# A change to a kernel

A Trainium2 kernel in Tile. Each change is traced through the code before it is run; then its result is given, and at the end why.

## The inputs

From the reference program:

~~~python
D_MODEL = 1024
BATCH = 1
SEQ = 1024
DEPTH = 1
DEC_BATCH = 1
DEC_SEQ = 64
PAST_LEN = 1024
CHUNK = 64
EPS = 1e-6
N_BRANCH = 3
POOL_WINDOWS = (2, 4, 8, 16)
POOL_GROUPS = 4
POOL_GW = D_MODEL // 8
D_A = POOL_GROUPS * POOL_GW
POOL_HIST = 16 - 1
SGU_LEN = 128
SGU_GROUPS = 4
D_B = D_MODEL // 2
SGU_GW = D_B // SGU_GROUPS
GLA_HEADS = 4
GLA_DK = D_MODEL // 2 // GLA_HEADS
GLA_DV = D_MODEL // GLA_HEADS
D_CK = GLA_HEADS * GLA_DK
D_CV = GLA_HEADS * GLA_DV
GLA_RANK = 16
GLA_NORMALIZER = 16.0
GLA_BLOCK = CHUNK // 4
SPLIT_SIZES = (D_A, D_A, D_B, D_B, D_B, D_CK, D_CK, D_CV, D_CV, GLA_RANK, N_BRANCH * D_MODEL)
D_IN = 2 * D_A + 3 * D_B + 2 * D_CK + 2 * D_CV + GLA_RANK + N_BRANCH * D_MODEL
kernel_name = "hybrid_pool_sgu_gla_streaming_step"
_drawn_inputs = setup_inputs
def setup_inputs(seed: int = 0) -> dict:
    key = jax.random.key(seed)
    ks = jax.random.split(key, 26)
    nrm = lambda k, shape, s: jax.random.normal(k, shape, jnp.float32) * s
    D = D_MODEL
    return {
        "x_prompt": nrm(ks[0], (BATCH, SEQ, D), 1.0),
        "x_sample": nrm(ks[1], (DEC_BATCH, DEC_SEQ, D), 1.0),
        "state_pool": nrm(ks[2], (DEPTH, DEC_BATCH, POOL_HIST, D_A), 1.0),
        "state_gla": nrm(ks[3], (DEPTH, DEC_BATCH, GLA_HEADS, GLA_DK, GLA_DV), 1.0),
        "c_prompt": nrm(ks[4], (BATCH, D), 1.0),
        "c_sample": nrm(ks[5], (DEC_BATCH, D), 1.0),
        "ada_w": nrm(ks[6], (DEPTH, D, 3 * D), 0.3 * D ** -0.5),
        "ada_b": nrm(ks[7], (DEPTH, 3 * D), 0.1),
        "pre_norm_g": 1.0 + nrm(ks[8], (DEPTH, D), 0.05),
        "post_norm_g": 1.0 + nrm(ks[9], (DEPTH, D), 0.05),
        "w_in": nrm(ks[10], (DEPTH, D, D_IN), D ** -0.5),
        "pool_w": nrm(ks[11], (DEPTH, POOL_GROUPS, POOL_GW, POOL_GW), POOL_GW ** -0.5),
        "pool_scale": 1.0 + nrm(ks[12], (DEPTH, D_A), 0.1),
        "sgu_norm_g": 1.0 + nrm(ks[13], (DEPTH, D_B), 0.05),
        "sgu_w": nrm(ks[14], (DEPTH, SGU_GROUPS, SGU_LEN, SGU_LEN), SGU_LEN ** -0.5),
        "sgu_b": 1.0 + nrm(ks[15], (DEPTH, SGU_GROUPS, SGU_LEN), 0.1),
        "gla_wa2": nrm(ks[16], (DEPTH, GLA_RANK, D_CK), GLA_RANK ** -0.5),
        "gla_ba": nrm(ks[17], (DEPTH, D_CK), 0.1),
        "gla_norm_g": 1.0 + nrm(ks[18], (DEPTH, GLA_DV), 0.05),
        "w_oa": nrm(ks[19], (DEPTH, D_A, D), D_A ** -0.5),
        "w_ob": nrm(ks[20], (DEPTH, D_B, D), D_B ** -0.5),
        "w_oc": nrm(ks[21], (DEPTH, D_CV, D), D_CV ** -0.5),
        "w_out": nrm(ks[22], (DEPTH, D, D), D ** -0.5),
    }
def setup_inputs(seed=0):
    import zlib
    import numpy as np
    out = dict(_drawn_inputs(seed))
    spreads = {}
    factors = {'state_pool': 5.544,
     'post_norm_g': 5.346,
     'pool_scale': 5.594,
     'sgu_b': 5.31,
     'gla_norm_g': 8.0}
    for name, (base, spread) in spreads.items():
        noise = np.random.default_rng([zlib.crc32(name.encode()), seed]).standard_normal(out[name].shape)
        drawn = base * np.exp(spread * noise) if base else spread * noise
        out[name] = __import__('jax').numpy.asarray(drawn.astype(out[name].dtype))
    for name, factor in factors.items():
        out[name] = (out[name] * factor).astype(out[name].dtype)
    return out
~~~

## The kernel

This version passes the check below. Parts that the changes do not touch are left out, as marked.

~~~python
from collections import deque
from contextlib import ExitStack
from itertools import cycle
import concourse.bass as bass
import concourse.tile as tile
from concourse import mybir
from concourse._compat import with_exitstack
F32 = mybir.dt.float32
F32R = mybir.dt.float32r
BF16 = mybir.dt.bfloat16
U8 = mybir.dt.uint8
AF = mybir.ActivationFunctionType
ALU = mybir.AluOpType
AX = mybir.AxisListType
PSUM = bass.MemoryType.PSUM
P = 128
# ... lines 17 to 21 left out
PC = TH + SH
CH = PC // 2
# ... lines 24 to 27 left out
O_A, O_GA, O_U, O_VB, O_GB = 0, 512, 1024, 1536, 2048
O_Q, O_K, O_VC, O_GC, O_ZLR, O_GM = 2560, 3072, 3584, 4608, 5632, 5648
# ... lines 30 to 43 left out
PLAIN = ("B11", "B21")
PRODUCTS = ("B11", "T2", "B21", "T3", "T1", "T4", "B22")
# ... lines 46 to 53 left out
class InOrder:
    def __init__(self, tc, eng, cur):
        self._tc, self._eng, self._cur, self._last = tc, eng, cur, None
    def __getattr__(self, name):
        f = getattr(self._eng, name)
        def call(*args, **kw):
            if self._eng not in self._cur["chain"]:
# ... lines 61 to 101 left out
):
    nc = tc.nc
    cur = {"chain": (nc.tensor, nc.sync)}
    act, dve, pool, pe, sp = (
        InOrder(tc, e, cur) for e in (nc.scalar, nc.vector, nc.gpsimd, nc.tensor, nc.sync)
    )
    adaw, win, woa, wob, woc, wout = ada_w[0], w_in[0], w_oa[0], w_ob[0], w_oc[0], w_out[0]
    cpool = ctx.enter_context(tc.tile_pool(name="cpool", bufs=1))
    mpool = ctx.enter_context(tc.tile_pool(name="mpool", bufs=1))
    bpool = ctx.enter_context(tc.tile_pool(name="bpool", bufs=1))
    dpool = ctx.enter_context(tc.tile_pool(name="dpool", bufs=1, space=bass.MemoryType.DRAM))
    wstack = ExitStack()
    wpool = wstack.enter_context(tc.tile_pool(name="wpool", bufs=1, side="right"))
    hpool = ctx.enter_context(tc.tile_pool(name="hpool", bufs=1))
    psum = ctx.enter_context(tc.tile_pool(name="psum", bufs=1, space=PSUM))
    first = ExitStack()
    c1pool = first.enter_context(tc.tile_pool(name="c1pool", bufs=1))
    serial = [0]
    def nm(base):
        serial[0] += 1
        return f"{base}_{serial[0]}"
    def const(shape, dt, name):
        return cpool.tile(shape, dt, name=name, tag=name, bufs=1)
    def const1(shape, dt, name, bufs=1):
        return c1pool.tile(shape, dt, name=nm(name), tag=name, bufs=bufs)
    def dram(shape, name):
        return dpool.tile(shape, F32, name=name, tag=name, bufs=1)
    def stage(name, dt):
        return bpool.tile([P, BLK], dt, name=nm(name), tag="s", bufs=9)
    def blk(name, dt=F32):
        return cur["blk"](name, dt)
    def xslot(i, dt=F32):
        return bpool.tile([P, PC], dt, name=nm("x"), tag=f"x{i}", bufs=1)
    def slot(i, dt=F32):
        return (hpool if i < NH else cur["more"]).tile([P, PC], dt, name=nm("h"), tag=f"h{i}", bufs=1)
    def wslot(i, dt=F32):
        return cur["most"].tile([P, PC], dt, name=nm("w"), tag=f"w{i}", bufs=1)
    def taker(places, make=slot):
        it = iter(places)
        held = []
        def take(name, dt=F32R):
            held.append(next(it))
            return make(held[-1], dt)
        take.held = held
        return take
    def ring(places, make=xslot):
        return taker(cycle(places), make)
    cur["blk"] = ring(range(NX))
    latest = {}
    def behind():
        es = ExitStack()
        for i in latest.values():
            es.enter_context(tc.issue_after(i.ins))
        return es
    def ahead():
        return tc.high_priority(AHEAD) if cur["ahead"] else behind()
    roles = {}
    def role(name, dt=F32):
        return roles[name](name, dt)[:, 0:TH]
    def small(n):
        return mpool.tile([P, 8], F32, name=nm("sm"), tag="small", bufs=14)
    def scratch():
        return mpool.tile([P, 512], BF16, name=nm("scr"), tag="scr", bufs=1)
# ... lines 165 to 172 stand in the diff
    one = cf[:, 0:P]
    recip = cf[:, P : P + 64].rearrange("p (g w) -> p g w", g=4)
    ident = cf[:, P + 64 :]
    crows = blk("crows")[:16, 0:P]
    rows = blk("rows")[:46, 0:P]
    cols = const([P, 62], F32, "cols")
    def rows_in(*pairs):
        for dst, src in pairs:
            sp.dma_start(dst, src.rearrange("o (r c) -> (o r) c", c=P))
    rows_in((crows[0:8, :], c_prompt), (crows[8:16, :], c_sample))
    sp.dma_start(cf, cst_f32)
    nhalf = const([P, 8], F32, "nhalf")
    dve.memset(nhalf, -0.5)
    pscale = const([P, 4], F32, "pscale")
    glag = const([P, 2], F32, "glag")
    th_c = const([P, 16], F32, "th_c")
    ccv = const([P, 16], F32, "ccv")
    cc = const([P, KB, 4], F32, "cc")
    ccs = const([P, KB, 4], F32R, "ccs")
    pair = const([4, 2], F32, "pair")
    pool.memset(cc, 0.0)
    mod_a = const([P, KB, 2], F32, "mod_a")
    mod_b = const([P, KB, 2], F32, "mod_b")
    ada_col = cols[:, 0:24]
    preg_col = cols[:, 24:32]
    ba_col = cols[:, 42:46]
    def condition():
        ps = apsum()
        c = cols[:, 46:62]
        pe.transpose(ps[:, 0:16], crows, ident[0:16, 0:16])
        dve.tensor_copy(c, ps[:, 0:16])
        act.activation(th_c, c, AF.Tanh, scale=0.5)
        dve.scalar_tensor_tensor(ccv, th_c, 1.0, c, op0=ALU.add, op1=ALU.mult)
        dve.tensor_scalar(
            cc[:, :, 0:2], ccv.rearrange("p (s k) -> p k s", s=2), 0.5, None, op0=ALU.mult
        )
        dve.tensor_copy(ccs[:, :, 0:2], cc[:, :, 0:2])
        dve.tensor_sub(ccs[:, :, 2:4], cc[:, :, 0:2], ccs[:, :, 0:2].bitcast(F32))
# ... lines 211 to 221 left out
        ps = apsum()
# ... lines 223 to 233 left out
    z_v = [[dram([P, 4, 256], f"z_v{i}_{j}") for j in range(2)] for i in range(4)]
# ... lines 235 to 244 left out
    def put_later(dst, src):
        later.append([LATER, dst, src])
    def dma(dst, src):
        if cur.get("in order"):
# ... lines 249 to 252 left out
    def tick(steps=1):
        for e in later:
            e[0] -= steps
        while later and later[0][0] <= 0:
            _, dst, src = later.pop(0)
            dma(dst, src)
# ... lines 259 to 266 left out
    def x_load(*rows):
        for i in rows:
# ... lines 269 to 272 left out
            xs.append((xt, m))
# ... lines 274 to 287 left out
    def split(src, dst, hi_eng, lo_eng):
        hi, lo = dst
        if hi_eng is act:
            latest[hi_eng] = act.copy(hi, src)
# ... lines 292 to 294 left out
    places = {n: [] for n in PRODUCTS}
    Hb = {n: [None] * 4 for n in PRODUCTS}
# ... lines 297 to 299 left out
    def x_sample_t():
        xt = xs[0][0]
        ps = apsum()
# ... lines 303 to 308 left out
        act.copy(xst, ps.rearrange("p (k n) -> p k n", k=KB))
    xT = {}
    def x_transpose(k, p):
        ps = apsum() if k % 4 == 3 else spsum()[:, 0, :]
# ... lines 313 to 321 left out
        else:
            latest[act] = act.copy(t, ps)
    def x_blocks(j):
        t = []
        for k in (2 * j, 2 * j + 1):
            tt = []
            for p in range(2):
                q = blk("t")[:, 0:PC]
# ... lines 330 to 343 left out
                tt.append(q)
            t.append(tt)
        strassen_b(Hb, j, t[0], t[1], taker(H_PLACES[j]))
    def strassen_b(dst, j, b1, b2, alloc):
# ... lines 348 to 354 left out
        t1, t2, t3, t4 = (stage("T", F32)[:, 0:PC] for _ in range(4))
        put("B11", b11, act, dve)
        dve.tensor_sub(t1, b12, b11)
        dve.tensor_sub(t2, b22, t1)
        put("T2", t2, act, dve)
        put("T1", t1, act, dve if dst is Hb and j == 3 else pool)
        with behind() if dst is Hb and j == 3 else ExitStack():
            put("B21", b21, act, dve)
            pool.tensor_sub(t3, b22, b12)
            put("T3", t3, act, dve)
            pool.tensor_sub(t4, b21, t2)
            put("T4", t4, act, dve)
            put("B22", b22, act, pool)
    def ada_load(q):
        out = []
        for k in range(KB):
            w = (slot(10 + 8 * q + k) if q else stage("adaw", F32))[:, 0:512]
            out.append(w)
# ... lines 373 to 380 left out
    def ada_row(q, ks=range(KB)):
        if q not in accs:
            accs[q] = apsum()
        for k in ks:
# ... lines 385 to 389 left out
            act.copy(hi, w)
# ... lines 391 to 393 left out
    def ada_shift_scale(q):
        m = late("modrow")[0:4, :]
        act.copy(m, accs[q][0:4, :])
# ... lines 397 to 412 left out
    def ada_gate():
        for j in range(2):
            accs = [const1([P, 512], F32, "late", 4) for _ in range(2)]
# ... lines 416 to 455 left out
    def whl(name, tag):
        return wpool.tile(
            [P, 512], F32R, name=nm(name), tag=tag, bufs=NW
        )
    turn = [0]
    def w_split(src, nkk):
        hi = whl("hi", "whi")[:, 0 : nkk * P].rearrange("p (k c) -> p k c", c=P)
        lo = whl("lo", "wlo")[:, 0 : nkk * P].rearrange("p (k c) -> p k c", c=P)
        turn[0] += 1
        with ahead():
            act.copy(hi, src)
            (pool if turn[0] % 3 == 0 else dve).tensor_sub(lo, src, hi.bitcast(F32))
        return hi, lo
    def w_raw(src, c0, nkk):
        v = src.rearrange("(k two p) n -> two p k n", two=2, p=P)
        raw = []
        for j in range(2):
            r = wpool.tile([P, 4, UC], F32, name=nm("raw"), tag="wraw", bufs=NRAW)
            sp.dma_start(r[:, :nkk, :], v[j][:, :, c0 : c0 + UC])
            raw.append(r)
        return raw
    def s_unit(src, c0, Bb, nkk, post, off=0, raw=None, feed=None):
        if raw is None:
            with ahead():
                raw = w_raw(src, c0, nkk)
        def A(i, j):
            return raw[j][:, :nkk, i * P : (i + 1) * P]
        def sf(a, b, sub):
            t = wpool.tile([P, 4, P], F32, name=nm("sf"), tag="wsf", bufs=3)
            t = t[:, :nkk, :]
            with ahead():
                e = dve if src is woc else pool
                (e.tensor_sub if sub else e.tensor_add)(t, a, b)
            return t
        s1 = sf(A(1, 0), A(1, 1), False)
        s2 = sf(s1, A(0, 0), True)
        def step(ps, w, name, kk, first):
            hi, lo = w
            bh, bl = Bb[name][kk]
            kw = {"skip_group_check": not first}
            for c in range(2):
                o = ps[:, c, 0:CH]
                cs = slice(c * CH, (c + 1) * CH)
                pe.matmul(o, hi[:, kk, :], bh[:, cs], start=(first and kk == 0), stop=False, **kw)
                pe.matmul(o, hi[:, kk, :], bl[:, cs], start=False, stop=False, **kw)
            for c in range(2):
                cs = slice(c * CH, (c + 1) * CH)
                pe.matmul(
                    ps[:, c, 0:CH], lo[:, kk, :], bh[:, cs], start=False, stop=(kk == nkk - 1), **kw
                )
        def product(ps, w, name, first):
            w = w_split(w, nkk)
            for kk in range(nkk):
# ... lines 509 to 534 stand in the diff
        post(0, 0, c11)
# ... lines 536 to 560 stand in the diff
    eye_m = cm[:, 448 : 448 + P]
    up_m = cm[:, 448 + P : 448 + 2 * P]
    def late_consts():
        plw = lc["plw"] = late("plw").rearrange("p (g d) -> p g d", g=4)
        sgub = lc["sgub"] = late("sgub")
        wmT = lc["wmT"] = late("wmT").rearrange("p (g i) -> p g i", g=4)
        for i in range(2):
            mt = blk("mask")[:, 0 : NCM // 2]
            ms_ = slice(i * NCM // 2, (i + 1) * NCM // 2)
            sp.dma_start(mt, cst_mask[:, ms_])
            pool.tensor_copy(cm[:, ms_], mt)
        sp.dma_start(plw, pool_w[0].rearrange("g c d -> c g d"))
        sp.dma_start(
            sgub, sgu_b[0].rearrange("g i -> (g i)").unsqueeze(0).broadcast_to([P, 512])
        )
        dve.memset(wmT, 0.0)
        ps = apsum()
        wt = blk("sguw")
        sp.dma_start(
            wt[:, 0:512].rearrange("p (g j) -> p g j", g=4), sgu_w[0].rearrange("g i j -> i g j")
        )
        for g in range(4):
            pe.transpose(ps[:, g * P : (g + 1) * P], wt[:, g * P : (g + 1) * P], ident)
        dve.copy_predicated(
            wmT,
            up_m.unsqueeze(1).broadcast_to([P, 4, P]),
            ps.rearrange("p (g i) -> p g i", g=4),
        )
        ht = blk("hist")
        sp.dma_start(ht[:HIST, 0:512], state_pool[0, 0])
        ps = apsum()
        for g in range(4):
            pe.transpose(
                ps[:, g * HIST : (g + 1) * HIST],
                ht[:HIST, g * P : (g + 1) * P],
                ident[:HIST, :HIST],
            )
        dve.tensor_copy(hist_s, ps[:, 0 : 4 * HIST].rearrange("p (g t) -> p g t", g=4))
    def decay_in():
        wa2 = late("wa2", F32R)[0:96, :]
        w3 = blk("w3")
        for i in range(6):
            sp.dma_start(w3[16 * i : 16 * i + 16, 0:512], gla_wa2[0])
        wz = blk("wz")[:, 0:P].rearrange("p (k n) -> p k n", k=KB)
        sp.dma_start(wz, win[:, O_ZLR : O_ZLR + 16].rearrange("(k p) n -> p k n", p=P))
        yield
        act.copy(wa2, w3[0:96, 0:512])
        dve.tensor_sub(wa2[64:96, :], w3[64:96, 0:512], wa2[64:96, :].bitcast(F32))
        wzs = const1([P, KB, 32], F32R, "once")
        act.copy(wzs[:, :, 0:16], wz)
        dve.tensor_sub(wzs[:, :, 16:32], wz, wzs[:, :, 0:16].bitcast(F32))
        yield wa2, wzs
    def decay(din):
        with behind():
# ... lines 615 to 621 stand in the diff
                    for part in Hb[name][kk]:
                        for c in range(2):
                            pe.matmul(
                                ps[0:32, c, 0:CH],
                                wzs[:, 2 * kk + odd, :],
                                part[:, c * CH : (c + 1) * CH],
                                start=(n == 0),
                                stop=(n == 8 * len(terms) - 1),
# ... lines 630 to 637 stand in the diff
            dve.tensor_add(halves(z), halves(d), acc[1 + p])
            zz = (late("z3", F32R)[0:96, :], const1([96, SH], F32R, "z3s", 2))
            for q, zq in zip(zz, (z[:, 0:TH], z[:, TH:PC])):
                act.copy(q[0:32, :], zq)
                act.copy(q[64:96, :], zq)
                dve.tensor_sub(q[32:64, :], zq, q[0:32, :].bitcast(F32))
            z3.append(zz)
        yield 7.0
        def soft(items):
            ats = []
            for src, dst, bias in items:
                n = dst.shape[1]
                at = blk("at")[:, 0:n]
                act.activation(at, src, AF.Abs, bias=bias)
                dve.tensor_scalar(dst, src, bias, 0.0, op0=ALU.add, op1=ALU.min)
                ats.append(at)
            for at in ats:
                last = act.activation(at, at, AF.Exp, scale=-1.0)
            with tc.issue_after(last.ins):
                for at in ats:
                    act.activation(at, at, AF.Ln, bias=1.0)
            for at, (src, dst, bias) in zip(ats, items):
                dve.tensor_sub(dst, dst, at)
        for pair in range(2):
            items, las = [], []
            for head in (2 * pair, 2 * pair + 1):
                for p in range(2):
                    ps = apsum()
                    pe.matmul(
                        ps, wa2[:, head * P : (head + 1) * P], z3[p][0],
                        start=True, stop=True,
                    )
                    la = blk("la")[:, 0:TH]
                    items.append((ps, la, ba_col[:, head : head + 1]))
                    las.append((head, p, la))
            soft(items)
            for head, p, la in las:
                bc = blk("bc")[:, 0:TH]
# ... lines 676 to 682 left out
        ps = apsum()
        items = []
        las = blk("las")[:, 0 : 4 * NS]
        for head in range(4):
# ... lines 687 to 695 left out
            items.append((ps[:, hs], las[:, hs], ba_col[:, head : head + 1]))
        soft(items)
        bc = blk("bc")[:, 0 : 4 * NS]
# ... lines 699 to 705 left out
    def win_unit(c0, post, off=0):
        return s_unit(win, c0, Hb, 4, post, off)
    def keep(dst):
        def post(i, p, t):
            store(dst[i], p, t[:, 0:PC])
        return post
    def post_v(head):
        def post(i, p, t):
            ps = apsum()
            for c in range(4):
                pe.transpose(ps[:, c * P : (c + 1) * P], t[:, c * P : (c + 1) * P], ident)
            vt = blk("vt")
            act.copy(vt[:, 0:512], ps)
            put_later(
                z_v[head][p][:, :, i * P : (i + 1) * P],
                vt[:, 0:512].rearrange("p (c d) -> p c d", c=4),
            )
            ps = apsum()
            pe.transpose(ps[:SH, 0:P], t[:, TH:PC], ident)
            vs = const1([SH, P], F32, "row", 2)
            act.copy(vs, ps[:SH, 0:P])
            put_later(z_vs[head][p * SH : (p + 1) * SH, i * P : (i + 1) * P], vs)
        return post
    def silu2(t):
        th = blk("th")[:, 0:PC]
        act.activation(th, t, AF.Tanh, scale=0.5)
        dve.scalar_tensor_tensor(t, th, 1.0, t, op0=ALU.add, op1=ALU.mult)
    def post_gc(head):
        def post(i, p, t):
            silu2(t[:, 0:PC])
            store(z_gc[2 * head + i], p, t[:, 0:PC])
        return post
    def post_gm(b0):
        def post(i, p, t):
            act.activation(t[:, 0:PC], t[:, 0:PC], AF.Tanh, scale=0.5)
            store(z_gm[b0 + i], p, t[:, 0:PC])
        return post
    st = {}
    def run_sum(e, n, w):
        cur_, step, base = e, 1, 0
        while step < w:
            nx = blk("run")
            dve.tensor_add(
                nx[:, base + step : n], cur_[:, base + step : n], cur_[:, base : n - step]
            )
            cur_, base, step = nx, base + step, step * 2
        return cur_
    def hist_out(dst, g, src):
        ps = apsum()
        pe.transpose(ps[:HIST, 0:P], src, ident)
        ho = const1([SH, P], F32, "row", 2)[:HIST, :]
        act.copy(ho, ps[:HIST, 0:P])
        put_later(dst[0, 0, :, g * P : (g + 1) * P], ho)
    def post_a(unit):
# ... lines 760 to 764 left out
        def post(i, p, t):
            g = 2 * unit + i
            w = WINDOWS[g]
            es = st.get(("es", g))
            if es is None:
                es = st["es", g] = const1([P, HIST + NS], F32, "es", 2)
                dve.tensor_copy(es[:, 0:HIST], hist_s[:, g, :])
            dve.tensor_copy(
                es[:, HIST + p * SH : HIST + (p + 1) * SH], t[:, HIST + TH : HIST + PC]
            )
            if p == 0:
                dve.memset(t[:, 0:HIST], 0.0)
                tail = st["tail", g] = const1([P, HIST], F32, "tail", 2)
                dve.tensor_copy(tail, t[:, TH : TH + HIST])
            else:
                dve.tensor_copy(t[:, 0:HIST], st.pop(("tail", g)))
                hist_out(new_pool_prompt, g, t[:, TH : TH + HIST])
            s = run_sum(t, HIST + TH, w)
            d = blk("d")
            mean_minus(d[:, 0:TH], s, t, TH, w)
            if p == 0:
                dve.tensor_mul(d[:, 0:16], s[:, HIST : HIST + 16], recip[:, g, :])
                dve.tensor_sub(d[:, 0:16], d[:, 0:16], t[:, HIST : HIST + 16])
            ps = apsum()
            pe.matmul(ps, lc["plw"][:, g, :], d[:, 0:TH], start=True, stop=True)
            yp = st["yp", g, p] = xslot(8 + 2 * i + p)
            act.activation(yp[:, 0:TH], ps, AF.Copy, scale=pscale[:, g : g + 1])
            if p == 1:
                st.pop(("es", g))
                hist_out(new_pool_sample, g, es[:, NS : NS + HIST])
                s = run_sum(es, HIST + NS, w)
                d = blk("ds")
                mean_minus(d[:, 0:NS], s, es, NS, w)
                ps = apsum()
                pe.matmul(ps[:, 0:NS], lc["plw"][:, g, :], d[:, 0:NS], start=True, stop=True)
                for q in range(2):
                    act.activation(
                        st["yp", g, q][:, TH:PC],
                        ps[:, q * SH : (q + 1) * SH],
                        AF.Copy,
                        scale=pscale[:, g : g + 1],
                    )
        return post
    def post_ga(unit):
        def post(i, p, t):
            g = 2 * unit + i
            silu2(t[:, 0:PC])
            yp = st.pop(("yp", g, p))
            pool.tensor_mul(t[:, 0:PC], t[:, 0:PC], yp[:, 0:PC])
            store(z_ya[g], p, t[:, 0:PC])
        return post
    def post_vb(unit):
        def post(i, p, t):
            g = 2 * unit + i
            gs = slice(g * P, (g + 1) * P)
            if not vtok:
                vtok.extend(xslot(i)[:, 0:512] for i in range(8))
                vtok.append(late("vtoks")[:NS, :])
            ps = apsum()
            for c in range(4):
                cs = slice(c * P, (c + 1) * P)
                pe.transpose(ps[:, cs], t[:, cs], ident)
            for c in range(4):
                cs = slice(c * P, (c + 1) * P)
                if c % 2:
                    dve.tensor_copy(vtok[4 * p + c][:, gs], ps[:, cs])
                else:
                    act.copy(vtok[4 * p + c][:, gs], ps[:, cs])
            ps = apsum()
            pe.transpose(ps[:SH, 0:P], t[:, TH:PC], ident)
            act.copy(vtok[8][p * SH : (p + 1) * SH, gs], ps[:SH, 0:P])
        return post
# ... lines 837 to 845 left out
    def sgu():
# ... lines 847 to 853 left out
        ps = apsum()
# ... lines 855 to 872 left out
        for p in range(2):
# ... lines 874 to 876 left out
            for g in range(4):
# ... lines 878 to 886 left out
                t = stage("t", F32)
# ... lines 888 to 896 left out
                y = load(z_ub[g], p * PC, PC, "ub", stage)
# ... lines 898 to 900 left out
    def post_u(unit):
        def post(i, p, t):
            st["u", 2 * unit + i, p] = t
        return post
    def post_gb(unit):
        def post(i, p, t):
            g = 2 * unit + i
            t = t[:, 0:PC]
            silu2(t)
            u = st.pop(("u", g, p))
            dve.scalar_tensor_tensor(t, t, 0.5, u[:, 0:PC], op0=ALU.mult, op1=ALU.mult)
            store(z_ub[g], p, t)
        return post
    def load(src, c0, n, name, alloc=None):
        t = (alloc or blk)(name, F32)
# ... lines 916 to 950 left out
    def snew():
        st["S"] = 1 - st.get("S", 1)
        return mpool.tile([P, 256], F32, name=nm("S"), tag=f"S{st['S']}", bufs=1)
    def rload(name, src, c0):
        return load(src, c0, TH, name, lambda name, dt: role(name))
    def gla(head, h):
# ... lines 957 to 960 left out
        for j in range(2):
# ... lines 962 to 965 left out
            vs.append(t)
# ... lines 967 to 1018 left out
        def two(name, src, lo_eng):
            hl = role(name, F32R), role(name + "lo", F32R)
            act.copy(hl[0], src)
            lo_eng.tensor_sub(hl[1], src, hl[0].bitcast(F32))
            return hl
        ps = apsum()
# ... lines 1025 to 1032 left out
        for c in range(4):
# ... lines 1034 to 1044 left out
            if state is None:
                act.copy(new, kv)
# ... lines 1047 to 1052 left out
            act.copy(osb[c // 2][:, (c % 2) * 256 : (c % 2 + 1) * 256], o)
# ... lines 1054 to 1071 left out
    def gla_sample():
# ... lines 1073 to 1091 left out
        ps = apsum()
# ... lines 1093 to 1095 left out
        act.copy(ktok[:NS, 0:512], ps[:NS, :])
        s0s = []
        for c in range(4):
# ... lines 1099 to 1102 left out
            s0s.append(s0)
# ... lines 1104 to 1130 left out
        ps = apsum()
# ... lines 1132 to 1153 left out
        ps = apsum()
# ... lines 1155 to 1180 left out
    def blocks_in(z, dst, spots):
        for j, where in spots:
            t = [
                [load(z[2 * j + i], p * PC, PC, "y", blk)[:, 0:PC] for p in range(2)]
# ... lines 1185 to 1188 left out
    def w_unit(src, c0, nk, alloc=None):
        out = []
        for k0 in range(0, nk, 4):
            r = wpool.tile([P, 4, UC], F32, name=nm("raw"), tag="wraw", bufs=NRAW)
# ... lines 1193 to 1195 left out
            for j in range(2):
# ... lines 1197 to 1203 left out
                with ahead():
                    act.copy(hi, s)
# ... lines 1206 to 1208 left out
    def post_m(br, u):
        def fetch(i, p):
            j = 2 * u + i
            th = load(z_gm[br * 8 + j], p * PC, PC, "gm", blk)[:, 0:PC]
            return th, br and load(z_m[j], p * PC, PC, "m", blk)[:, 0:PC]
# ... lines 1214 to 1218 left out
        def post(i, p, t):
            j, t = 2 * u + i, t[:, 0:PC]
            th, m = early.get((i, p)) or fetch(i, p)
            dve.scalar_tensor_tensor(t, th, 1.0, t, op0=ALU.add, op1=ALU.mult)
            if br:
                (pool if br == 2 and (p or u < 3) else dve).tensor_add(t, t, m)
            store(z_m[j], p, t)
            if br == 2:
                pool.tensor_copy(msum[0][:, j, p * SH : (p + 1) * SH], t[:, TH:PC])
                if u == 3:
                    fresh[i, p] = t
                    if p == 0:
                        m_put(PLAIN[i], 3, t)
        return post
    Bp = {}
    def pairs_in(z, dst, places_):
        alloc = taker(places_)
        for k in range(4):
            for p in range(2):
                dst[k, p] = pair_in(z[k], p, alloc, blk)
                yield 1.0
    def plain_units(w, src):
        n = 0
        for u in range(4):
            with ahead():
                wk = w_unit(w, u * UC, 4)
            for i in range(2):
                j = 2 * u + i
                for p in range(2):
                    ps = third if n % 3 == 2 else spsum()
                    n += 1
                    for k in range(4):
                        wh, wl = (x[:, i * P : (i + 1) * P] for x in wk[k])
                        bh, bl = src[k, p]
                        for c in range(2):
                            o, cs = ps[:, c, 0:CH], slice(c * CH, (c + 1) * CH)
                            pe.matmul(o, wh, bh[:, cs], start=(k == 0), stop=False)
                            pe.matmul(o, wh, bl[:, cs], start=False, stop=False)
                        for c in range(2):
                            o, cs = ps[:, c, 0:CH], slice(c * CH, (c + 1) * CH)
                            pe.matmul(o, wl, bh[:, cs], start=False, stop=(k == 3))
                    th = load(z_gm[8 + j], p * PC, PC, "gm", blk)[:, 0:PC]
                    t = stage("t", F32)[:, 0:PC]
                    dve.scalar_tensor_tensor(
                        halves(t), halves(th), 1.0, ps[:, :, 0:CH], op0=ALU.add, op1=ALU.mult
                    )
                    m = load(z_m[j], p * PC, PC, "m", blk)[:, 0:PC]
# ... lines 1266 to 1281 left out
    def m_load(k, p, spots):
        t, spot = take()
        dma(t, z_m[k][:, p * PC : (p + 1) * PC])
        spots.append(spot)
# ... lines 1286 to 1291 left out
    def m_sums(j):
# ... lines 1293 to 1299 left out
        m_put("T2", j, b11)
        yield
        pool.tensor_sub(b12, b22, b12)
        m_put("T3", j, b12)
# ... lines 1304 to 1306 left out
        m_put("T4", j, b21)
# ... lines 1308 to 1312 left out
        m_put("T1", j, b11)
# ... lines 1314 to 1316 left out
        m_put("B22", j, m_load(2 * j + 1, 1, spots))
# ... lines 1318 to 1333 left out
    def wo_in(n):
# ... lines 1335 to 1337 left out
        def drop(name):
            give(kept.pop(name)[1])
        for kk in range(4):
            a00, a01, a10, a11 = ((i, j, kk) for i in range(2) for j in range(2))
            if n == 0:
                out.append(wo_split(kept[a00][0]))
            elif n == 1:
                out.append(wo_split(kept[a01][0]))
                drop(a01)
            elif n == 2:
                op(pool, "tensor_sub", a00, a00, a10)
                op(dve, "tensor_sub", a11, a11, a00)
                out.append(wo_split(kept[a11][0]))
                kept["s2", kk] = kept.pop(a11)
            elif n == 3:
                out.append(wo_split(kept[a00][0]))
                drop(a00)
            elif n == 4:
                kept["A10", kk] = wo_split(kept[a10][0])
                out.append(wo_split(kept[a11][0]))
                op(dve, "tensor_add", a10, a10, a11)
                drop(a11)
            elif n == 5:
                out.append(wo_split(kept[a10][0]))
                drop(a10)
            else:
                op(dve, "tensor_sub", a01, a01, ("s2", kk))
                out.append(wo_split(kept[a01][0]))
                drop(a01)
                drop(("s2", kk))
        return out
    def out_phase(w, sums):
# ... lines 1370 to 1375 left out
        ms = [take(F32R)[0][:, 0:512].rearrange("p (k n) -> p k n", k=4) for _ in range(2)]
        for h in range(2):
            src = msum[0][:, 4 * h : 4 * h + 4, :]
            act.copy(ms[h][:, :, 0:NS], src)
            dve.tensor_sub(ms[h][:, :, NS:], src, ms[h][:, :, 0:NS].bitcast(F32))
        ss = [small(2) for _ in range(9)]
        ob = {}
        def final(i, h, t, eng, n=P):
# ... lines 1384 to 1388 left out
            pending.append((i, n))
        pending, xr = [], {}
        def x_again(*blocks):
            for i in blocks:
                n = NS if i == 8 else P
                xr[i] = [take() for _ in range(2)]
                for j in range(2):
                    dma(xr[i][j][0][:n, 0:512], x_src(i)[:, j * 512 : (j + 1) * 512])
        def finish():
            if not pending:
                return
            i, n = pending.pop()
# ... lines 1401 to 1423 left out
        def tail_out(h, ps):
            t = take()[0][:, 0:512]
            act.copy(t[:NS, :], ps[NS : 2 * NS, :])
            dve.tensor_add(t[:NS, :], t[:NS, :], ps[:NS, :])
            final(8, h, t, pool, NS)
        held, part = [], {}
        tps = {}
        for n, name in enumerate(("B11", "B21", "T2", "T3", "T4", "T1", "B22")):
            if n < 6:
                nxt = wo_in(n + 1)
            if n == 0:
                wo_load(2, range(2))
                next(sums[3])
# ... lines 1437 to 1439 left out
            if 1 < n < 6:
                for g in sums:
                    next(g)
# ... lines 1443 to 1448 left out
            for i in range(4):
                if n == 0 and i % 2 == 0:
                    held.append(spsum())
                if n == 5 and i == 2:
                    more = spsum()
                if n == 1 or n > 4 and i < 2:
                    ps = third[:, i % 2, :]
# ... lines 1456 to 1466 left out
                if n in (0, 2, 3):
                    part[n, i] = take()[0][:, 0:512]
                    act.copy(part[n, i], ps)
# ... lines 1470 to 1488 left out
                    tps[0] = apsum()
                tail(tps[0], w, n, n == 0, n == 1)
            if n == 3:
                tps[1] = apsum()
                tail(tps[1], [kept["A10", kk] for kk in range(4)], 0, True, False)
                for kk in range(4):
                    give(*kept["A10", kk][2:])
            if n == 4:
                tail(tps[1], w, 1, False, True)
            for kk in range(4):
                give(*Mb[name, kk][2:], *w[kk][2:])
            w = nxt
            if n == 3:
                gate_in(1)
                tail_out(0, tps[0])
            elif n == 4:
                finish()
                tail_out(1, tps[1])
            elif n == 5:
                finish()
        finish()
    def run(*gens):
        for g in gens:
            for _ in g:
                tick()
    def chain(*gens):
        for g in gens:
            yield from g
    def weave(main, side, ratio):
        credit = 0.0
        for c in main:
            tick()
            credit += c * ratio
            while credit > 0:
                try:
                    credit -= next(side)
                    tick()
# ... lines 1526 to 1531 stand in the diff
        x_load(8, 0, 1, 2, 3, 4, 5, 6, 7)
        aw = [ada_load(0)]
        columns_in()
        aw += [ada_load(1)]
        raw = w_raw(win, O_Q, 4)
        aw += [ada_load(2)]
        din = decay_in()
        next(din)
        aw += [ada_load(3)]
        cur["blk"] = ring([*range(4, 12), 0, 1])
        x_norm(xs[0:1])
        x_sample_t()
        x_norm(xs[1:5])
        for k in range(KB):
            x_transpose(k, 0)
            if k % 2:
                x_norm(xs[5 + k // 2 : 6 + k // 2])
        for k in range(KB):
            ada_row(0, [k])
            x_transpose(k, 1)
        columns()
        for j in range(3):
            n = 2 if j else 0
            ada_row(j + 1, range(n))
            ada_shift_scale(j)
            ada_row(j + 1, range(n, KB))
            if j < 2:
                x_blocks(j)
        def feed(j):
            if j == 0:
                x_blocks(2)
                ada_shift_scale(3)
            if j == 2:
                x_blocks(3)
                cur["blk"] = ring([10, 11, *range(10)])
            if j == 4:
# ... lines 1568 to 1576 stand in the diff
        run(win_unit(O_K + 256, keep(z_k[2:4])))
        vs = [win_unit(O_VC + head * 256, post_v(head)) for head in range(4)]
        gcs = [win_unit(O_GC + head * 256, post_gc(head)) for head in range(4)]
        gm = [win_unit(O_GM + j * 256, post_gm(2 * j)) for j in range(12)]
        for name, where in ROLES.items():
            roles[name] = ring(where)
        cur["blk"] = stage
        run(vs[0], gcs[0])
        weave(
            chain(*(g for i in range(1, 4) for g in (vs[i], gcs[i]))),
            chain(gla(0, 0), gla(0, 1), gla(1, 0)),
            R1,
        )
        cur["blk"] = ring(range(8))
        for u in range(2):
            run(
                win_unit(O_A + u * 256, post_a(u), off=HIST),
                win_unit(O_GA + u * 256, post_ga(u)),
            )
# ... lines 1596 to 1613 stand in the diff
            for g in gm[3:]:
                for i, c in enumerate(g):
                    yield c
                    if i % 2 == 0:
                        next(gate_steps, None)
        def last_heads():
            yield from gla(2, 1)
            yield from gla(3, 0)
            yield from gla(3, 1)
# ... lines 1623 to 1629 stand in the diff
        for n in PRODUCTS:
            places[n].clear()
        return out
    def operand():
        return {n: [None] * 4 for n in PRODUCTS}
    def fed(j):
        pass
    cur["blk"] = ring(range(NX))
    free = in_order()
    Ab, Bb, Cb = operand(), operand(), operand()
    run(blocks_in(z_ya, Ab, ((0, free[0:14]), (1, free[14:28]))))
    a_free = in_order()
    def units(w, blocks, nkk, br, us=range(4)):
        for u in us:
            yield from s_unit(
                w, u * UC, blocks, nkk, post_m(br, u), feed=None if u else fed
            )
# ... lines 1647 to 1653 stand in the diff
    rest = [*rest[16:], *a_free]
    weave(
        plain_units(wob, Bp),
        blocks_in(z_yc, Cb, ((j, rest[14 * j : 14 * j + 14]) for j in range(3))),
        0.08,
    )
    last = blocks_in(z_yc, Cb, ((3, rest[42:45] + free[28:39]),))
    idle = free[39:44]
    msum.append(slot(idle.pop())[:, 0:512].rearrange("p (k n) -> p k n", k=KB))
# ... lines 1663 to 1669 stand in the diff
    sums = [m_sums(j) for j in range(4)]
    w = []
    steps = (
# ... lines 1673 to 1679 stand in the diff
    tick(LATER)
    cur["blk"] = stage
    cur["in order"] = True
    give(*((xslot, i) for i in range(4, NX)))
    wstack.close()
    wo_load(1)
    cur["most"] = ctx.enter_context(tc.tile_pool(name="most", bufs=1, side="right"))
    give(*((wslot, i) for i in range(12)))
    run(out_phase(w, sums))
    tick(LATER)
_INS = [
    "x_prompt", "x_sample", "state_pool", "state_gla", "c_prompt", "c_sample", "ada_w", "ada_b",
    "pre_norm_g", "post_norm_g", "w_in", "pool_w", "pool_scale", "sgu_norm_g", "sgu_w", "sgu_b",
    "gla_wa2", "gla_ba", "gla_norm_g", "w_oa", "w_ob", "w_oc", "w_out",
]
_OUTS = [
    (1, 1024, 1024), (1, 64, 1024), (1, 1, 15, 512), (1, 1, 4, 128, 256), (1, 1, 15, 512),
    (1, 1, 4, 128, 256), (1, 1, 64, 512),
]
def _constants():
    import numpy as np
    f = np.ones((P, NCF), np.float32)
    for g, w in enumerate(WINDOWS):
        for t in range(16):
            f[:, P + g * 16 + t] = np.float32(1.0) / np.float32(min(w, t + 1))
    f[:, P + 64 :] = np.eye(P, dtype=np.float32)
    u = np.zeros((P, NCM), np.float32)
    j = np.arange(P)[:, None]
    i = np.arange(P)[None, :]
    for li, s in enumerate(LEVELS):
        ok = (j // (2 * s) == i // (2 * s)) & (j % (2 * s) < s) & (i % (2 * s) >= s)
        right = ok[:, (np.arange(P) % (2 * s)) >= s]
        u[:, li * 64 : (li + 1) * 64] = right
    u[:, 448 : 448 + P] = j == i
    u[:, 448 + P :] = j <= i
    return f, u
def kernel(**inputs):
    import numpy as _np
    import concourse.bacc as _bacc
    import concourse.tile as _tile
    from concourse import mybir as _mybir
    from concourse.bass_utils import run_bass_kernel_spmd as _run
# ... lines 1722 to 1726 left out
    for name, a in given:
        arrays[f"in_{name}_dram"] = a
        args.append(
# ... lines 1730 to 1733 left out
    for i, shape in enumerate(_OUTS):
        args.append(
# ... lines 1736 to 1741 left out
~~~

## The check

Each version is built for the chip and then run in the instruction-level simulator with its race detector on. The run must end, and the outputs must be finite and agree with the reference within bounds. A version can fail by a data race, a semaphore race, a deadlock, NaN or inf, wrong values, a read of memory that it has not written, or a refusal by the build. The simulator fills memory that was never written with NaN and refuses most reads of bytes that still belong to an earlier tile. Tile gives a tile its slot at its first write; tiles of one tag take their slots in the order in which the code first writes them, while other ready work may be reordered; a deadlock over slots is found when the kernel is built.

## Change 1, to the kernel above

~~~diff
--- before.py
+++ after.py
@@ -165,8 +165,11 @@
     third = psum.tile([P, 2, 512], F32, name="third", tag="third", bufs=1)
     def apsum():
         return psum.tile([P, 512], F32, name=nm("aps"), tag="aps", bufs=2)
+    pair_ps = [psum.tile([P, 2, 512], F32, name=f"sps{i}", tag=f"sps{i}", bufs=1) for i in range(2)]
+    pair_turn = [0]
     def spsum():
-        return psum.tile([P, 2, 512], F32, name=nm("sps"), tag="sps", bufs=2)
+        pair_turn[0] += 1
+        return pair_ps[1 - pair_turn[0] % 2]
     def halves(ap):
         return ap.rearrange("p (c n) -> p c n", c=2)
     cf = const([P, NCF], F32, "cf")
@@ -509,26 +512,37 @@
                 step(ps, w, name, kk, first)
         def view(t):
             return halves(t[:, off : off + PC])
-        pA, pB = spsum(), spsum()
-        vA, vB = pA[:, :, 0:CH], pB[:, :, 0:CH]
+        (pA, pB), pC = pair_ps, third
+        vA, vB, vC = (x[:, :, 0:CH] for x in (pA, pB, pC))
+        u, c22 = stage("u", F32), stage("c22", F32)
+        blk_now = cur["blk"]
         if feed:
-            pC = third
+            assert not unfinished
             ws = [w_split(w, nkk) for w in (A(0, 0), s2, s1)]
             for kk in range(nkk):
                 feed(kk)
                 for ps, w, name in zip((pA, pB, pC), ws, ("B11", "T2", "T1")):
                     step(ps, w, name, kk, True)
             feed(nkk)
+            p1 = stage("p1", F32)
+            act.copy(view(p1), vA)
+            yield nkk
+            dve.tensor_add(view(u), view(p1), vB)
+            act.copy(vB, view(u))
+            act.copy(view(c22), vC)
+            yield nkk
+            yield nkk
         else:
             product(pA, A(0, 0), "B11", True)
-        p1 = stage("p1", F32)
-        act.copy(view(p1), vA)
-        yield nkk
-        if not feed:
-            product(pB, s2, "T2", True)
-        u2 = stage("u2", F32)
-        dve.tensor_add(view(u2), view(p1), vB)
-        yield nkk
+            yield nkk
+            yield from finish_unit()
+            act.copy(vB, vA)
+            product(pB, s2, "T2", False)
+            act.copy(view(u), vB)
+            yield nkk
+            product(pC, s1, "T1", True)
+            act.copy(view(c22), vC)
+            yield nkk
         product(pA, A(0, 1), "B21", False)
         c11 = stage("c11", F32)
         act.copy(view(c11), vA)
@@ -536,25 +550,30 @@
         yield nkk
         s3 = sf(A(0, 0), A(1, 0), True)
         product(pB, s3, "T3", False)
-        u3 = stage("u3", F32)
-        dve.tensor_add(view(u3), view(p1), vB)
-        yield nkk
-        if not feed:
-            pC = third
-            product(pC, s1, "T1", True)
-        vC = pC[:, :, 0:CH]
-        dve.tensor_add(view(u3), view(u3), vC)
-        yield nkk
-        product(pB, A(1, 1), "T4", False)
-        dve.tensor_add(view(p1), view(p1), vB)
-        post(1, 0, p1)
+        dve.tensor_add(view(c22), view(c22), vB)
         yield nkk
         s4 = sf(A(0, 1), s2, True)
-        product(pC, s4, "B22", False)
-        dve.tensor_add(view(u2), view(u2), vC)
-        post(0, 1, u2)
-        post(1, 1, u3)
-        yield nkk
+        def rest():
+            product(pB, A(1, 1), "T4", False)
+            c21 = stage("c21", F32)
+            act.copy(view(c21), vB)
+            post(1, 0, c21)
+            yield nkk
+            product(pC, s4, "B22", False)
+            dve.tensor_add(view(u), view(u), vC)
+            post(0, 1, u)
+            post(1, 1, c22)
+            yield nkk
+        unfinished.append((rest(), blk_now))
+    unfinished = []
+    def finish_unit():
+        while unfinished:
+            g, own = unfinished.pop()
+            for _ in range(2):
+                now, cur["blk"] = cur["blk"], own
+                c = next(g)
+                cur["blk"] = now
+                yield c
     lc = {}
     hist_s = const1([P, 4, HIST], F32, "hist_s")
     cm = const([P, NCM], U8, "cm")
@@ -615,7 +634,7 @@
             wa2, wzs = next(din)
         acc = []
         for terms in ((("B11", 0),), (("B21", 1),), (("T1", 0), ("B22", 1))):
-            ps = third if len(acc) == 2 else spsum()
+            ps = (*pair_ps, third)[len(acc)]
             n = 0
             for name, odd in terms:
                 for kk in range(4):
@@ -630,8 +649,10 @@
                             )
                         n += 1
             acc.append(ps[0:32, :, 0:CH])
-        d = blk("zd")[0:32, 0:PC]
-        act.copy(halves(d), acc[0])
+            if len(acc) == 1:
+                d = blk("zd")[0:32, 0:PC]
+                act.copy(halves(d), acc[0])
+                yield 2.0
         z3 = []
         for p in range(2):
             z = blk("z")[0:32, 0:PC]
@@ -1526,6 +1547,11 @@
                 except StopIteration:
                     credit = -1e9
         run(side)
+    def entered(g):
+        for _ in range(3):
+            next(g)
+            tick()
+        return g
     with first:
         cur["ahead"] = False
         condition()
@@ -1568,9 +1594,13 @@
                 cur["chain"] = ()
                 cur["ahead"] = True
         run(s_unit(win, O_Q, Hb, 4, keep(z_q[0:2]), raw=raw, feed=feed))
+        low = decay(din)
+        next(low)
+        run(finish_unit())
+        next(low)
         weave(
             chain(win_unit(O_K, keep(z_k[0:2])), win_unit(O_Q + 256, keep(z_q[2:4]))),
-            decay(din),
+            low,
             1.0,
         )
         late_consts()
@@ -1596,18 +1626,20 @@
         cur["blk"] = ring([11])
         roles["X"] = ring([8, 9])
         weave(
-            chain(
-                *(
-                    win_unit(o + u * 256, post(u))
-                    for u in range(2)
-                    for o, post in ((O_U, post_u), (O_GB, post_gb))
+            entered(
+                chain(
+                    *(
+                        win_unit(o + u * 256, post(u))
+                        for u in range(2)
+                        for o, post in ((O_U, post_u), (O_GB, post_gb))
+                    )
                 )
             ),
             chain(gla(1, 1), gla(2, 0)),
             R2,
         )
         run(win_unit(O_VB, post_vb(0)), win_unit(O_VB + 256, post_vb(1)))
-        weave(sgu(), chain(*gm[0:3]), 3.0)
+        weave(sgu(), entered(chain(*gm[0:3])), 3.0)
         roles["X"] = ring(ROLES["X"])
         gate_steps = ada_gate()
         def last_units():
@@ -1623,7 +1655,7 @@
             roles["X"] = ring([8, 9])
             yield from gla_sample()
         weave(last_units(), last_heads(), R3)
-        run(gate_steps)
+        run(gate_steps, finish_unit())
         tick(LATER)
     def in_order():
         out = [i for n in PRODUCTS for i in places[n]]
@@ -1647,7 +1679,7 @@
     cur["more"] = ctx.enter_context(tc.tile_pool(name="more", bufs=1))
     rest = [*free[28:56], *range(NH, NH + 5)]
     weave(
-        units(woa, Ab, 2, 0),
+        chain(units(woa, Ab, 2, 0), finish_unit()),
         pairs_in(z_yb, Bp, rest[0:16]),
         0.2,
     )
@@ -1663,7 +1695,7 @@
     def fed(j):
         if j == 0:
             run(last)
-    run(units(woc, Cb, 4, 2, range(3)))
+    run(units(woc, Cb, 4, 2, range(3)), finish_unit())
     cur["blk"] = ring(range(4, NX))
     give(*((slot, i) for i in idle))
     give(*((xslot, i) for i in range(4)))
@@ -1673,7 +1705,8 @@
         lambda: (wo_load(0), w.extend(wo_in(0))), lambda: m_plain(0), lambda: m_plain(1),
         lambda: next(sums[0]), lambda: next(sums[1]), lambda: next(sums[2]), lambda: None,
     )
-    for n, step in zip(PRODUCTS, zip(units(woc, Cb, 4, 2, (3,)), steps)):
+    whole = chain(units(woc, Cb, 4, 2, (3,)), finish_unit())
+    for n, step in zip(("B11", "T2", "T1", "B21", "T3", "T4", "B22"), zip(whole, steps)):
         give(*((slot, i) for i in places[n]))
         step[1]()
         tick()
~~~

### Trace

1. Hunks in order.
 - `spsum()` now alternates between two permanent tiles `sps0`/`sps1` (2 banks each).
 - `s_unit`: product order becomes B11, T2, T1, B21, T3, then a deferred `rest()` with T4 and B22. `act.copy(vB, vA)` seeds PSUM. Stage tiles are now `u`, `c22`, `c11`, `c21`, and `p1` in the feed branch. The `unfinished` list and `finish_unit` are new.
 - `decay`: fixed PSUM tiles and an extra `yield 2.0`.
 - `entered` takes three steps before a weave.
 - Call sites: decay is split around `run(finish_unit())`; two weaves get `entered`; drains are added after the gate steps, woa and woc; the product tuple for `give` is reordered.

2. PSUM space. `third` 2 banks, `aps` 2×1, `sps0`+`sps1` 2×2: 8 banks, as with the old `bufs=2`. CH = 544/2 = 272 fp32 columns, inside one bank per `c`.

3. Does T2 add to the seed, or overwrite it? `product(pB, s2, "T2", False)` issues only `start=False`. The Trainium skill's PSUM page says ScalarE writes leave the written bits alone, and a matmul without the first flag adds where the bit is set. So pB's bits in columns 0:272, all four quadrants, must be set before every seed.
 - Unit 1 (feed) issues T2 with `first=True` on full partitions in both banks: bits set. Its own seed `act.copy(vB, view(u))` is used by T3: adds.
 - `decay` then writes `ps[0:32, c, 0:CH]` on `pair_ps[1]` with `start=(n == 0)` for both c. That clears only quadrant 0 of each bank and sets the same 272 columns again. Quadrants 1 to 3 stay set.
 - Later non-feed units never start a group on pB, so the bits stay.
 - `plain_units` starts with `o = ps[:, c, 0:CH]` on full partitions: set again before woc.
 - `x_transpose` uses `spsum()` only before the feed unit's starts.
 The seed is therefore added on every trip.

4. Algebra for the non-feed unit. vA=B11; vB=B11+T2 → `u`; vC=T1 → `c22`; vA+B21 → `c11`; vB+T3, so `c22`=T1+B11+T2+T3; vB+T4 → `c21`; vC=T1+B22, so `u`=B11+T2+T1+B22. Old results: c11 the same; p1+(T2+T3+T4); u2+(T1+B22); u3=p1+(T2+T3)+T1. All four agree, with the same `post` indices. In the feed unit `u`=p1+T2, copied into vB; identical afterwards.

5. Operand legality: ScalarE PSUM fp32 → PSUM fp32, different banks; legal, 4-byte writes. The DVE adds take one PSUM input each. `skip_group_check` is true for `first=False`.

6. Does the next unit overwrite pB or pC before the deferred products finish? The next unit writes only pA, yields, and runs `yield from finish_unit()`. Only then comes `act.copy(vB, vA)`. T4 and B22 are emitted and read (`act.copy(view(c21), vB)`, `tensor_add(..., vC)`) first. pA was last read for `c11`, before B11'. These are tracked tiles, so Tile inserts the waits, bank conflicts included.

7. Decay. `next(low)` emits acc0 on `pair_ps[0]`, copies it to `d`, and yields. pB and pC still hold unfinished sums at that moment, and neither is touched. `run(finish_unit())` completes them. The second `next(low)` fills `pair_ps[1]` and `third`, and reads both before `yield 7.0`. The yield lies at loop level, outside `with behind()`, whose printed body is `wa2, wzs = next(din)`.

8. Pool `wsf`, bufs=3: at a unit boundary s4 (pending), s1' and s2' are alive: exactly 3. s3' is written after the finish, when s4 has been split. `wraw`: pending T4 holds raw[1], raw[0] is free after s3/B21. Even with two slots, B11' needs only raw'[0] and T4's split follows it, releasing raw[1]; no cycle.

9. Stage tag, 9 slots. Old peak in a unit: p1, u2, u3, c11. New: u, c22 and one of c11/c21. `u` and `c22` get slots at first write, so unit n+1's pair comes after unit n's finish. In U/GB: 4 held + 3 = 7, below the older 8.

10. Cross-unit posts. `post_ga` pops `yp` at B21 or later, after the previous unit's deferred `post_a`. x8 is taken again in A(1)'s `post(0,0)`, after GA(0)'s deferred posts. `rest` runs under `own`, so `th` comes from the original ring. Before gla(1,1) takes x8/x9, `entered` does B11 plus both finish steps, so every `yp` is consumed. `sgu()` needs all of `vtok`; `entered(chain(*gm[0:3]))` is evaluated before sgu's body starts, so VB(1) is finished.

11. `assert not unfinished`: O_Q is first; woa u=0 follows `run(gate_steps, finish_unit())`; woc u=0 follows the chained finish. Holds.

12. Final unit: `run(units(...range(3)), finish_unit())` empties the list, so `whole` yields B11, T2, T1, B21, T3, then T4, B22: seven, matching the new tuple and seven steps. `give` follows each product's emission. `m_put` for (0,0) moves from yield 3 to yield 4, with more places given. No early release.

13. Delayed stores: can a load precede its store? For z_ub: the last GB post comes in VB(0)'s third step; 5+7+3 = 15 ticks pass before sgu, against 14 before. For z_v head 0 p=0, the last post now comes in gcs[0]'s second step, leaving about 7 ticks before gla(0,0) starts; formerly about 10. gcs[0]'s p=0 second post falls in vs[1]'s second step, after gla(0,0) has begun, since that weave has no `entered`. `LATER`, `R1`, the load body and the place of the gc load are left out, so this remains open; the output gate is naturally used late in `gla`.

14. `post_m` may prefetch (`early`, lines left out) while the previous unit's posts are pending. For u=3 of br 2, where nothing is pending, it is harmless; elsewhere it is not printed. In out_phase, `more` is the third `spsum()` and equals `held[0]`. T1 and B22 go there at n=5, after the T4 step n=4, which fits finished held sums.

15. Weighing: the riskiest new access is T2 accumulating onto a ScalarE seed; the feed unit's `step(ps, w, name, kk, True)` and decay's `start=(n == 0)` over the same columns close it. No printed line gives a fault; what remains is the tick distance in step 13. The forecast is a pass.

Verdict before the run: it passes the check (chance of passing: 77 in 100).

### Result

The version passed the check. It also gave the right result on a Trainium2 chip.

## Why change 1 passed

A near version deadlocked:

~~~text
DeadlockException: Deadlock detected!
Tile x_1009_5798 (needed by I-5800, InstTensorTensor from kernel.py::61) is waiting for a slot of tag 'x10' of pool 'bpool' (bufs=1); all of that tag's slots are held by x_948_5514.
Tile x_1022_5893 (needed by I-5894, InstTensorTensor from kernel.py::61) is waiting for a slot of tag 'x9' of pool 'bpool' (bufs=1); all of that tag's slots are held by x_958_5561.
Tile x_1021_5887 (needed by I-5888, InstActivation from kernel.py::61) is waiting for a slot of tag 'x1' of pool 'bpool' (bufs=1); all of that tag's slots are held by x_1004_5788.
[cut]
~~~

From that version to this one:

~~~diff
--- before.py
+++ after.py
@@ -1548,4 +1548,9 @@
                     credit = -1e9
         run(side)
+    def entered(g):
+        for _ in range(3):
+            next(g)
+            tick()
+        return g
     with first:
         cur["ahead"] = False
@@ -1622,9 +1627,11 @@
         roles["X"] = ring([8, 9])
         weave(
-            chain(
-                *(
-                    win_unit(o + u * 256, post(u))
-                    for u in range(2)
-                    for o, post in ((O_U, post_u), (O_GB, post_gb))
+            entered(
+                chain(
+                    *(
+                        win_unit(o + u * 256, post(u))
+                        for u in range(2)
+                        for o, post in ((O_U, post_u), (O_GB, post_gb))
+                    )
                 )
             ),
@@ -1633,9 +1640,5 @@
         )
         run(win_unit(O_VB, post_vb(0)), win_unit(O_VB + 256, post_vb(1)))
-        side = chain(*gm[0:3])
-        for _ in range(3):
-            next(side)
-            tick()
-        weave(sgu(), side, 3.0)
+        weave(sgu(), entered(chain(*gm[0:3])), 3.0)
         roles["X"] = ring(ROLES["X"])
         gate_steps = ada_gate()
~~~

In `s_unit`, `rest()` defers T4, B22 and three posts into the next unit. For the second GA unit, those are `post(1, 0, c21)`, `post(0, 1, u)` and `post(1, 1, c22)`. They pop the `yp` tiles from `xslot(8 + 2 * i + p)`, which are x10, x9 and x11. The weave's side, `gla(1,1)`, reuses upper x slots, with `roles["X"] = ring([8, 9])`.

In this version `entered(...)` takes three steps before the weave: B11 of the first U unit, then both steps of `yield from finish_unit()`. Every `yp` reader is therefore emitted before `gla(1, 1)` asks for a slot.

The near version passed the bare chain. The weave took one main step, B11, and then let the side write new x tiles while the GA posts were pending. Its message shows x10 held by `x_948_5514` and x9 by `x_958_5561`, two of the three slots with unread `yp`. These holders are likely the `yp` tiles; their numbers fit the write order x10 before x9. The x1 line is likely a consequence. The message is cut and `ROLES` is not printed.

The rule comes from the message and the code: a tag with `bufs=1` cannot be written anew while a reader of its old tile depends on work that itself waits for the new one. The `gm` part of the near diff only rewrites the same three steps.

The trace in hindsight. The forecast was right. Step 10 decided it: it names x8/x9, counts "B11 plus both finish steps" and ties them to `entered` before `gla(1,1)`, though it did not name x10 or x11 there. Step 13 is false in "against 14 before": counting the tick after the posting step, as its own 15 does, the old code gives 1+7+7 = 15. The open `z_v` and `z_gc` store distance in step 13 is settled for the simulator by its pass; the chip's right result shows no harm there. Step 14 is also false in "T1 and B22 go there at n=5": `more` is taken at n=5, but the printed tuple puts B22 at n=6, and for `i < 2` both products use `third`. Step 8's "no cycle" was argued for two slots, with `NRAW` unprinted; step 13 rested on `LATER` and `R1`, and step 14 on left-out lines for `early` and for where T1 and B22 go; the build's success settles the slot doubt.

To carry over. When a change defers a unit's last reads into the next unit, check at each switch to other work that reuses the same single-buffer tags that those reads are emitted first, counting generator steps up to the last deferred one.
